# A change to a kernel

A Trainium2 kernel in Tile. Each change is traced through the code before it is run; then its result is given, and at the end why.

## The inputs

From the reference program:

~~~python
D_MODEL = 1024
BATCH = 1
SEQ = 512
DEPTH = 1
EPS = 1e-6
A_HEAD_DIM = 64
A_HEADS_PER_GROUP = 4
A_GROUPS = ((128, 1), (512, 4), (2048, 16))
A_HEADS = A_HEADS_PER_GROUP * len(A_GROUPS)
A_WIDTH = A_HEADS * A_HEAD_DIM
A_OUT = A_HEADS_PER_GROUP * A_HEAD_DIM
A_ROT_DIM = A_HEAD_DIM // 4
A_ROPE_THETA = 500000.0
B_HEADS = 8
B_NOPE = 64
B_ROPE = 32
B_QK = B_NOPE + B_ROPE
B_V = 64
B_Q_RANK = 512
B_KV_RANK = 256
B_ROPE_THETA = 10000.0
B_BLOCK = 128
B_OUT = B_HEADS * B_V
D_FF = 4 * D_MODEL
IN_A = 3 * A_WIDTH
IN_B = B_Q_RANK + B_KV_RANK + B_ROPE
IN_G = 2 * D_MODEL
IN_TOTAL = IN_A + IN_B + IN_G
CHUNK = 64
Q_BLOCK = 128
NEG_BIG = -1e30
EXP_CLIP = 60.0
D_MIX = D_MODEL
N_MIXERS = 4
GROUP_W = D_MIX // N_MIXERS
S5_CH = 16
S5_GROUPS = GROUP_W // S5_CH
S5_STATE = 64
S5_DT_MIN = 1e-3
S5_DT_MAX = 1e-1
HG_HEADS = 4
HG_DH = GROUP_W // HG_HEADS
FOX_HEADS = 4
FOX_DH = GROUP_W // FOX_HEADS
ML_HEADS = 4
ML_DH = GROUP_W // ML_HEADS
ML_CONV = 4
F32 = jnp.float32
def setup_inputs(seed=0):
    out = dict(first_inputs(seed))
    for name, value in second_inputs(seed + 1).items():
        if name != "x":
            out[name + "_2"] = value
    return out
def setup_inputs(seed=0):
    import zlib
    import numpy as np
    out = dict(_drawn_inputs(seed))
    spreads = {}
    factors = {'b_gate': 7.981,
     's5_lambda_re_2': 64.0,
     's5_c_re_2': 2.726,
     'mix_gain_2': 5.301,
     'ln_mix_pre_2': 3.481,
     'ln_mix_post_2': 4.694,
     'ln_ffn_pre_2': 4.369,
     'ln_ffn_post_2': 22.994,
     's5_b_re_2': 2.791,
     's5_b_im_2': 2.947,
     's5_c_im_2': 5.696}
    for name, (base, spread) in spreads.items():
        noise = np.random.default_rng([zlib.crc32(name.encode()), seed]).standard_normal(out[name].shape)
        drawn = base * np.exp(spread * noise) if base else spread * noise
        out[name] = jnp.asarray(drawn.astype(out[name].dtype))
    for name, factor in factors.items():
        out[name] = (out[name] * factor).astype(out[name].dtype)
    return out
~~~

## The kernel

This version passes the check below. Parts that the changes do not touch are left out, as marked.

~~~python
import math
from contextlib import ExitStack, contextmanager
import numpy as np
import concourse.bass as bass
import concourse.tile as tile
from concourse import mybir
from concourse._compat import with_exitstack
F32 = mybir.dt.float32
F32R = mybir.dt.float32r
BF16 = mybir.dt.bfloat16
U32 = mybir.dt.uint32
I32 = mybir.dt.int32
AF = mybir.ActivationFunctionType
OP = mybir.AluOpType
AX = mybir.AxisListType
D = 1024
T = 512
KD = D // 128
EPS = 1e-6
NEG = -1e30
# ... lines 21 to 24 left out
def _units():
# ... lines 26 to 29 left out
    for g in range(3):
        for nm in ("q", "k", "v"):
# ... lines 32 to 34 left out
            for h, (k0, n) in enumerate(TMK[len(c)]):
                u[f"A{nm}{g}", h] = ("w_in", rows(k0, n), c)
# ... lines 37 to 54 left out
    for m in range(8):
        for g, n in enumerate(FF1):
            u["ff2", m, g] = ("w_ff2", rows(sum(FF1[:g]), n), list(range(128 * m, 128 * m + 128)))
    for nm, c0 in (("s5u", 0), ("hq", 256), ("hf", 512), ("fq", 1280), ("fk", 1536), ("mq", 2052), ("mk", 2308)):
        for m in range(2):
            u[nm, m] = ("w_in_2", rows(0, 8), list(range(c0 + 128 * m, c0 + 128 * m + 128)))
    for nm, c0 in (("hi", 768), ("hg", 1024), ("fv", 1792), ("mv", 2564), ("mo", 2820)):
# ... lines 62 to 64 left out
        for h, (k0, n) in enumerate(TMK[len(c)]):
# ... lines 66 to 71 left out
    for m in range(8):
        for g, n in enumerate(FF2):
# ... lines 74 to 91 left out
def _perm(g):
    n = np.arange(T)
# ... lines 94 to 96 left out
def _rope(tok, theta, rot):
    half = rot // 2
    f = np.float32
    inv = f(theta) ** (-(np.arange(half, dtype=f) * f(2.0) / f(rot)))
# ... lines 101 to 103 left out
def _consts():
# ... lines 105 to 117 left out
    ms = [np.where(o, 0.0, NEG) for o in ok]
    c["mask"] = np.concatenate(ms, 1).astype(np.float32)
# ... lines 120 to 135 left out
def _hmasks():
# ... lines 137 to 139 left out
    for L in (1, 2, 4, 8, 16, 32):
        m.append((s // (2 * L) == t // (2 * L)) & ((s // L) % 2 == 0) & ((t // L) % 2 == 1))
    return np.concatenate(m, 1).astype(np.uint32)
def pack(inp):
# ... lines 144 to 155 left out
    for k, (o, n) in PV.items():
        pv[:, o:o + n] = inp[k].reshape(n, 128).T
    xT = np.ascontiguousarray(inp["x"].reshape(T, KD, 128).transpose(2, 1, 0))
# ... lines 159 to 173 left out
    put("d", np.ascontiguousarray(inp["s5_d_2"].reshape(8, 32).T))
    put("gb", np.broadcast_to(inp["gate_bias_2"][None, :], (128, 12)))
    put("conv", inp["mlstm_conv_w_2"].reshape(4, 4, 128).transpose(2, 1, 0))
    put("wglu", inp["s5_w_glu_2"].reshape(2, 128, 256).transpose(1, 0, 2))
    return {"xT": xT, "wp": wp, "pv": pv, "cst": np.ascontiguousarray(cst), "p2": p2, "hm": _hmasks()}
@with_exitstack
def program(ctx: ExitStack, tc: tile.TileContext, A, out):
    nc = tc.nc
# ... lines 182 to 188 stand in the diff
    psum = ctx.enter_context(tc.tile_pool(name="ps", bufs=1, space=bass.MemoryType.PSUM))
    dram = ctx.enter_context(tc.tile_pool(name="scr", bufs=1, space=bass.MemoryType.DRAM))
    class CTX:
        pass
    @contextmanager
    def phase(name, **bufs):
# ... lines 195 to 199 left out
    def u(nm="u", dt=F32, tag="u"):
        if tag in GLOBAL:
            return gpool.tile([128, 512], dt, name=nm, tag=tag, bufs=GLOBAL[tag])
        return CTX.up.tile([128, 512], dt, name=nm, tag=tag, bufs=CTX.bufs[tag])
    def acc():
        return psum.tile([128, 512], F32, name="acc", tag="acc", bufs=4)
    def mps():
        return psum.tile([128, 512], F32, name="mps", tag="mps", bufs=2)
    def ops():
        return psum.tile([128, 512], F32, name="ops", tag="ops", bufs=2)
    def small(n, nm="s", bufs=8, p=128):
        return CTX.sp.tile([p, n], F32, name=nm, tag=f"s{nm}", bufs=bufs)
    pv = cp.tile([128, NPV], F32, name="pv")
    nc.scalar.dma_start(out=pv, in_=A["pv"])
# ... lines 214 to 223 left out
    def wload(keys, pieces=1, between=None, eng=DVE):
        tiles = []
        for key in keys:
            _, r, c = UNITS[key]
            n = len(r) * len(c)
            new = lambda nm, dt, bufs: wpool.tile([128, 1024], dt, name=nm, tag=nm, bufs=bufs)[:, 0:n]
            tiles.append((new("wraw", F32, WB[0]), new("whi", F32R, WB[1]), new("wlo", F32R, WB[1]),
                          UOFF[key], n, len(r)))
        for p in range(pieces):
            cut = lambda n: slice(p * n // pieces, (p + 1) * n // pieces)
            for raw, hi, lo, o, n, nk in tiles:
                nc.sync.dma_start(out=raw[:, cut(n)],
                                  in_=A["wp"][o:o + 128 * n].rearrange("(p n) -> p n", p=128)[:, cut(n)])
# ... lines 237 to 244 left out
    def wunit(*key):
        return wload([key[0] if len(key) == 1 else key])[0]
    def ktiles(units, col=0, n=128):
        return [(hi[:, k, col:col + n], lo[:, k, col:col + n]) for hi, lo in units for k in range(hi.shape[1])]
    def wtile(keys, eng=DVE):
        return ktiles([wload([key], eng=eng)[0] for key in keys])
    def wrows(nm, n, eng=DVE):
        return ktiles([wload([(nm, h)], eng=eng)[0] for h in range(len(TMK[n]))], 0, n)
    def mm3(ps, w, x, first, last):
        PE.matmul(ps, lhsT=w[0], rhs=x[0], start=first, stop=False)
        PE.matmul(ps, lhsT=w[0], rhs=x[1], start=False, stop=False)
        PE.matmul(ps, lhsT=w[1], rhs=x[0], start=False, stop=last)
# ... lines 257 to 265 left out
    def last_pe():
        return next(i for i in reversed(nc.cur_bb.bb.instructions) if i.engine == mybir.EngineType.PE)
    ALL = slice(0, T)
    HALF = (slice(0, 256), slice(256, 512))
    def lin(ps, w, xs, ts=ALL, ks=None):
        n = len(xs)
        for k in ks or range(n):
            mm3(ps, w[k], (xs[k][0][:, ts], xs[k][1][:, ts]), k == 0, k == n - 1)
    def lin_fm(xs, keys, eng=DVE):
        ps = acc()
        lin(ps, wtile(keys, eng), xs)
        return ps
    @contextmanager
    def in_order(engine):
        ins = nc.cur_bb.bb.instructions
        mark = ins[-1]
        yield
        start = next(k for k in reversed(range(len(ins))) if ins[k] is mark) + 1
        prev = None
        for i in [i for i in ins[start:] if i.engine == engine]:
            if prev is not None:
                tc.add_manual_dep(i, prev.name, mybir.DependencyInfo(
                    mybir.DependencyClass.NoSync, mybir.DependencyReason.DATA), reason="in order")
            prev = i
    def woven(steps, hooks):
        with in_order(mybir.EngineType.PE):
            for i, st in enumerate(steps):
                st()
                if i + 1 in hooks:
                    hooks[i + 1]()
            for i in sorted(hooks):
                if i > len(steps):
                    hooks[i]()
    def layer(ms, keys, xs, sink, first=0, carry=None, last=0, post=None, nxt=None, ahead=(), late=None):
        n = len(xs)
        head, body, tail = ms[:first], ms[first:len(ms) - last], ms[len(ms) - last:]
# ... lines 302 to 327 stand in the diff
            if i < len(ahead):
# ... lines 329 to 335 stand in the diff
            pss = {m: acc() for m in tail}
            for m in tail:
                lin(pss[m][:, HALF[0]], ws[m], xs, HALF[0])
                sink(m, pss[m][:, HALF[0]], HALF[0])
            woven([mm(pss[m][:, HALF[1]], ws[m], k, HALF[1]) for m in tail for k in range(n)],
                  {3: lambda: post.sums(HALF[0]), 13: lambda: post.spread(HALF[0])})
            for m in tail:
                sink(m, pss[m][:, HALF[1]], HALF[1])
            post.apply(HALF[0], nxt)
    class Fill:
        def __init__(self, lag=1):
            self.plan, self.later = [], [None] * lag
        def __call__(self, n=1):
            for _ in range(n):
                f = None
                while self.plan:
                    f = next(self.plan[0], 0)
# ... lines 353 to 355 left out
                    self.plan.pop(0)
# ... lines 357 to 360 left out
    def lin_tm(ps, xs, pick, w, c0, n):
        K = len(xs)
        for k in range(K):
            wh, wl = w[k]
            xh, xl = pick(xs[k][0]), pick(xs[k][1])
            mm3(ps, (xh, xl), (wh[:, c0:c0 + n], wl[:, c0:c0 + n]), k == 0, k == K - 1)
    class SumSq:
        def __init__(self):
            self.t, self.seen, self.extra = None, set(), {}
        def add(self, src, ts=ALL, eng=None, keep=False):
# ... lines 371 to 373 left out
            if n == (0, T):
                if not self.seen:
                    self.seen = {(h.start, h.stop) for h in HALF}
                    ACT.activation(self.t, src, AF.Square)
                else:
                    for h in HALF:
# ... lines 380 to 390 left out
        def sums(self, picks=None, ts=ALL):
            ps = mps()
            if picks is None:
                parts = []
                for h in HALF:
                    if ts.start <= h.start < ts.stop:
                        for t in (0, 128):
                            parts.append([self.t[:, h.start + t:h.start + t + 128]] +
                                         [e[:, t:t + 128] for e in self.extra.get(h.start, ())])
            else:
                parts = [[p(self.t)] for p in picks]
            for i, p in enumerate(parts):
                for n, a in enumerate(p):
                    PE.matmul(ps[0:a.shape[1], i:i + 1], lhsT=a, rhs=ones[:, 0:1], start=(n == 0),
                              stop=(n == len(p) - 1))
            return ps[:, 0:len(parts)]
# ... lines 407 to 411 left out
        DVE.tensor_scalar(t.bitcast(I32), xh.bitcast(I32), 1, None, op0=OP.logical_shift_right)
# ... lines 413 to 418 left out
    def spread(r, n=4):
        ps = mps()
        for i in range(n):
            PE.matmul(ps[:, 128 * i:128 * i + 128], lhsT=r[:, i:i + 1].to_broadcast([128, 128]), rhs=ident,
                      start=True, stop=True)
        return ps
    class Post:
        def __init__(self, gk, old, new, pre=None):
            self.gk, self.old, self.new, self.pre, self.ss = gk, old, new, pre, SumSq()
            self.ys = [u("y", tag="h") for _ in range(8)]
        def sink(self, m, ps, ts, part=None):
            y = self.ys[m][:, ts]
            if part is None:
                ACT.copy(y, ps)
            else:
                DVE.tensor_tensor(y, ps, part, op=OP.add)
            self.ss.add(ps if part is None else y, ts, POOL, keep=(m == 7))
        def sums(self, ts):
            j0, n = ts.start // 128, (ts.stop - ts.start) // 128
            self.r = r = cp.tile([128, 4], F32, name="rpost", tag="rpost", bufs=4)[:, 0:n]
            sums = self.ss.sums(ts=ts)
            if self.pre is None:
                rsq(r, sums, D)
            else:
                p = self.pre[:, j0:j0 + n]
                q = cp.tile([128, 4], F32, name="rpost2", tag="rpost2", bufs=2)[:, 0:n]
                DVE.tensor_tensor(q, p, p, op=OP.mult)
                DVE.tensor_tensor(q, q, sums, op=OP.mult)
                rsq(r, q, D)
                DVE.tensor_tensor(r, r, p, op=OP.mult)
        def spread(self, ts):
            self.R = spread(self.r, 2)[:, 0:256]
        def apply(self, ts, nxt):
            ys = [y[:, ts] for y in self.ys]
            hs = []
            for m in (0, 4):
                h = gpool.tile([128, 4, 256], F32, name="hr", tag="hr", bufs=2)
                nc.sync.dma_start(out=h, in_=self.old[:, m:m + 4, ts])
                hs += [h[:, i] for i in range(4)]
            with in_order(mybir.EngineType.DVE):
                for m in range(10):
                    if m < 8:
                        DVE.tensor_tensor(ys[m], ys[m], self.R, op=OP.mult)
                    if 1 <= m < 9:
                        DVE.scalar_tensor_tensor(ys[m - 1], ys[m - 1], pvc(self.gk, m - 1), hs[m - 1],
                                                 op0=OP.mult, op1=OP.add)
                        if nxt is not None:
                            nxt.high(self.ys[m - 1], m - 1, ts)
                        else:
                            nc.sync.dma_start(out=self.new[:, m - 1, ts], in_=ys[m - 1])
                    if m >= 2 and nxt is not None:
                        nxt.low(self.ys[m - 2], m - 2, ts)
            if nxt is not None and ts.start:
                for m in range(8):
                    nc.sync.dma_start(out=self.new[:, m, :], in_=self.ys[m])
    class Pre:
        def __init__(self, gk):
            self.gk, self.ss = gk, SumSq()
            self.xs = [(u("xh", F32R, tag="xs"), u("xl", F32R, tag="xs")) for _ in range(KD)]
            self.r = cp.tile([128, 4], F32, name=f"r_{gk}")
            self.R = None
        def high(self, h, k, ts):
            ACT.activation(self.xs[k][0][:, ts], h[:, ts], AF.Copy, scale=pvc(self.gk, k))
            self.ss.add(h[:, ts], ts, POOL, keep=(k >= 6))
        def low(self, h, k, ts):
            hi, lo = self.xs[k]
            DVE.scalar_tensor_tensor(lo[:, ts], h[:, ts], pvc(self.gk, k), hi.bitcast(F32)[:, ts],
                                     op0=OP.mult, op1=OP.subtract)
        def rows(self):
            self.R = u("R")
        def sums(self, ts):
            rsq(self.r[:, ts.start // 128:ts.stop // 128], self.ss.sums(ts=ts), D)
        def spread(self, ts):
            ACT.copy(self.R[:, ts], spread(self.r[:, ts.start // 128:ts.stop // 128], 2)[:, 0:256])
    def rope(X, tab, rot, eng):
        m, h = X.shape[0:2]
        half = rot // 2
# ... lines 496 to 500 left out
        eng.tensor_tensor(t2[:, :, 0:half], X[:, :, half:rot], b(tab[:, rot:rot + half]), op=OP.mult)
        eng.tensor_tensor(t2[:, :, half:rot], X[:, :, 0:half], b(tab[:, rot + half:2 * rot]), op=OP.mult)
        eng.tensor_tensor(X, t1, t2, op=OP.add)
    def tokpick(g, j):
        if g == 0:
            return lambda a: a[:, 128 * j:128 * j + 128]
        return lambda a: a[:, j:T:4]
    def mix1(new):
# ... lines 509 to 514 left out
        xs = []
        ssx = SumSq()
        def inputs(p):
            for k in (2 * p, 2 * p + 1):
                nc.sync.dma_start(out=H[k], in_=A["xT"][:, k, :])
                xs.append(split(H[k], pvc("norm_mix_pre", k), tag="xs", nm="x"))
        NZ = 3
        ws = [ktiles([w]) for w in wload([("Bz", m) for m in range(NZ)], 4, inputs)]
        nc.sync.dma_start(out=cst, in_=A["cst"][:, 0:nr])
        nc.sync.dma_start(out=ropes, in_=A["cst"][:, nr:nm_])
        nc.gpsimd.dma_start(out=maskb, in_=A["cst"][:, nm_:nm_ + 768])
        POOL.tensor_copy(identb, ident)
        zp = [acc() for _ in range(NZ)]
        for k in range(KD):
            for m in range(NZ):
                mm3(zp[m], ws[m][k], xs[k], k == 0, k == KD - 1)
# ... lines 531 to 539 left out
        for m in range(NZ, 6):
            zsink(m, lin_fm(xs, [("Bz", m)]))
        def shpick(b):
            lo, hi = max(128 * b - 64, 0), min(128 * b + 64, T)
            return lambda a: a[:, lo:hi]
        picks = [tokpick(g, j) for g in range(2) for j in range(4)] + [shpick(b) for b in range(5)]
        rps = ssx.sums(picks)
# ... lines 547 to 550 left out
        RX = u("RX")
        ACT.copy(RX, spread(r_tm))
# ... lines 553 to 565 left out
        with in_order(mybir.EngineType.PE):
            gates, OA, OB = mixers1(xs, zs, r_tm, rho, RX, rp, maskb, shpick)
        mix = []
        for m in range(8):
# ... lines 570 to 573 left out
            pa, pb = acc(), acc()
# ... lines 575 to 579 left out
            POOL.tensor_tensor(ta, ta, tb, op=OP.add)
            mix.append(split(ta, 0.5, tag="g", nm="mx"))
        po = Post("norm_mix_post", A["xT"], new)
        pre = Pre("norm_mlp_pre")
        layer(list(range(8)), lambda m: [("out", m)], mix, po.sink, last=TAIL, post=po, nxt=pre)
        return po, pre
    def mixers1(xs, zs, r_tm, rho, RX, rp, maskb, shpick):
        fill = Fill(2)
        scr = dram.tile([3, T, 8], F32, name="scr")
        kpeT = u("kpeT")[0:32]
        QKV = {g: {} for g in range(3)}
        def proj_v(g):
# ... lines 592 to 594 left out
            for j in range(5 if g == 0 else 4):
                ps = acc()
                m = 64 if g == 0 and j in (0, 4) else 128
                lin_tm(ps[0:m, 0:n], xs, shpick(j) if g == 0 else tokpick(g, j), us, 0, n)
# ... lines 599 to 605 left out
                if g == 0:
                    kp = small(32, "kp", 3)
                    ACT.activation(kp[0:m], ps[0:m, 256:288], AF.Copy, scale=r_tm[0:m, rc:rc + 1])
                    rope(kp[0:m, None, :], rp("ropeS", j, 64)[0:m], 32, POOL)
# ... lines 610 to 614 left out
        def proj_qk(g, nm):
            us = wrows(f"A{nm}{g}", 256)
            res = QKV[g][nm] = [u(f"{nm}T", tag="g"), u(f"{nm}T", tag="g")]
            tps = {}
            for j in range(4):
                ps = acc()
                lin_tm(ps[:, 0:256], xs, tokpick(g, j), us, 0, 256)
# ... lines 622 to 625 left out
                rope(t.rearrange("p (h d) -> p h d", h=4)[:, :, 0:16], rp("ropeA", 4 * (g > 0) + j, 32), 16, POOL)
# ... lines 627 to 647 left out
        def rows_b():
            DVE.tensor_scalar(rq, rho[:, 0:4], sB, None, op0=OP.mult)
            ACT.copy(RK, spread(rho[:, 4:8]))
        def proj_qr():
            us = ktiles([wunit("uqr")], 0, 256)
            for j in range(4):
                ps = acc()
# ... lines 655 to 670 left out
        def proj_vb():
            us = ktiles([wunit("uv")], 0, 512)
            for j in range(4):
                ps = acc()
# ... lines 675 to 677 left out
        def proj_pair(p):
            w = wtile([("uq", p)])
            ps = acc()
# ... lines 681 to 687 left out
            w = wtile([("uk", p)])
            ps = acc()
# ... lines 690 to 698 left out
        class ItemA:
# ... lines 700 to 705 left out
            def blocks(self, j):
                if self.g:
                    return [(128 * j, 128, j)]
                lo, hi = max(128 * j - 64, 0), min(128 * j + 192, T)
# ... lines 710 to 713 left out
            def scores(self):
# ... lines 715 to 717 left out
                S, self.P = acc(), u("P")
                Sv, Pv = (self.view(x, 1)[:, :, :, 0, 0:W] for x in (S, self.P))
                for jj, j in enumerate(self.js):
# ... lines 721 to 729 left out
                for jj, j in enumerate(self.js):
# ... lines 731 to 737 left out
            def turn(self):
# ... lines 739 to 741 left out
                for jj, j in enumerate(self.js):
                    for a in range(2):
                        for b, (c0, w, _) in enumerate(self.blocks(j)):
# ... lines 745 to 749 left out
                else:
                    for b, (c0, w, _) in enumerate(self.blocks(self.j0)):
                        cpy(PTv[0:w, 0, :, b], tpv[0:w, 0, :, b])
            def out(self):
                g, jp, e = self.g, self.j0 // 2, self.e
                if (g, jp) not in pos:
                    pos[g, jp] = ops()
                po = pos[g, jp].rearrange("p (j h d) -> p j h d", j=2, h=4)
                PTv = self.view(self.PT, self.nb)
                for jj, j in enumerate(self.js):
                    for a in range(2):
                        h = 2 * a + e
                        for b, (c0, w, v) in enumerate(self.blocks(j)):
# ... lines 763 to 767 left out
        def weights_a():
# ... lines 769 to 771 left out
            for o, pat in enumerate(("(i p) e -> p i e", "(p i) e -> p i e")):
# ... lines 773 to 788 left out
            for (g, jp), o in OG.items():
                x = 4 * (g > 0) + 2 * jp
                ov = o.rearrange("p (j h d) -> p j h d", j=2, h=4)
                POOL.tensor_tensor(ov, ov, w[:, x:x + 2, g, :, None].to_broadcast([128, 2, 4, 64]), op=OP.mult)
        OA = []
        def combine_a():
            for a in range(2):
                ps = acc()
                for g in range(3):
                    for j in range(4):
                        dst = ps[:, 128 * j:128 * j + 128] if g == 0 else ps[:, j:T:4]
# ... lines 800 to 803 left out
        class ItemB:
            def __init__(self, p, i, e):
                self.p, self.i, self.e = p, i, e
            def scores(self):
# ... lines 808 to 810 left out
                S = acc()
# ... lines 812 to 824 left out
            def out(self):
                p, i, e = self.p, self.i, self.e
                if i == 0 and e == 0:
                    pos["b", p] = ops()
# ... lines 829 to 847 left out
        def gate(m, tag):
            w, ps = wtile([("G", m)]), acc()
            lin(ps, w, xs, ks=range(0, 4))
            yield
            lin(ps, w, xs, ks=range(4, 8))
            gt = gates[m] = u("gt", tag=tag)
            DVE.tensor_tensor(gt, ps, RX, op=OP.mult)
# ... lines 855 to 862 left out
        for g in range(3):
            fill.plan.extend([proj_v(g), proj_qk(g, "q"), proj_qk(g, "k")])
        fill.plan.extend([mixed([proj_qr(), proj_vb()], (0, 0, 1, 0, 1, 0, 1, 1)), proj_pair(0)] + [gate(m, "g") for m in order[0:2]])
# ... lines 866 to 875 left out
        for n in range(len(items) + 4):
            if n < len(items):
                if n >= 16 and (n - 16) % 8 == 0:
                    p = (n - 16) // 8
                    if p < 3:
                        fill.plan.append(proj_pair(p + 1))
                    else:
                        fill.plan.extend(gate(m, "z") for m in order[2:14])
# ... lines 884 to 902 left out
        fill.plan.extend(gate(m, "g") for m in order[14:16])
        while fill.plan:
            fill()
        return gates, OA, OB
    def groups(sizes, tiles, xs, sink, carry, down, hid, post, nxt, between=()):
# ... lines 908 to 910 left out
        for g, n in enumerate(sizes):
            ms = list(range(n0, n0 + n))
            todo = [x for m in ms[lead:] for x in tiles(m)]
            layer(todo, lambda key: [key], xs, sink, first=0 if g else HEAD, carry=carry)
            lead = 1 if g + 1 < len(sizes) else 0
            layer([x for m in range(n0 + n, n0 + n + lead) for x in tiles(m)], lambda key: [key], xs, sink)
# ... lines 917 to 919 left out
            layer(list(range(8)), lambda m: [down(m, g)], [hid[m] for m in ms],
                  lambda m, ps, ts: part(g, last, m, ps, ts), last=TAIL if last else 0, post=post, nxt=nxt)
            n0 += n
    def add_part(po):
        def sink(g, last, m, ps, ts):
            y = po.ys[m][:, ts]
            if g == 0:
                ACT.copy(y, ps)
            elif not last:
                DVE.tensor_tensor(y, ps, y, op=OP.add)
            else:
                po.sink(m, ps, ts, part=y)
        return sink
    def ffn1(carry, old, new, between):
        r2 = cp.tile([128, 4], F32, name="r2f")
        pre = carry[1]
        hid = {}
        def sink(key, ps, ts):
            m = key[1]
            if m not in hid:
                hid[m] = u("hidh", F32R, tag="hid"), u("hidl", F32R, tag="hid")
            hi, lo = (t[:, ts] for t in hid[m])
            a = u("relu")[:, ts]
            ACT.activation(a, ps, AF.Relu)
            ACT.activation(hi, a, AF.Square)
            POOL.tensor_tensor(a, a, a, op=OP.mult)
            DVE.tensor_tensor(lo, a, hi.bitcast(F32), op=OP.subtract)
        def stats():
            DVE.tensor_scalar(r2, pre.ss.sums(), 1.0 / D, EPS, op0=OP.mult, op1=OP.add)
# ... lines 949 to 952 left out
        groups(FF1, lambda m: [("ff1", m)], pre.xs, sink, carry, lambda m, g: ("ff2", m, g), hid, po, nxt,
               [stats] + between[1:])
        return po, nxt
    def cmul(re, im, ar, ai, br, bi, t, eng=POOL):
# ... lines 957 to 962 left out
    class S5:
        def scalars(self):
            n5 = P2OFF["gb"][0]
            self.p2 = p2 = CTX.cp.tile([128, n5], F32, name="p2")
            nc.scalar.dma_start(out=p2, in_=A["p2"][:, 0:n5])
# ... lines 968 to 1032 left out
        def maps(self, hb):
# ... lines 1034 to 1038 left out
            for t in VP + CP + [C0]:
                POOL.memset(t, 0.0)
            def pad(dst, i, src, neg=False):
                d = dst.rearrange("p (b i e q) -> p b i e q", b=4, i=4, e=2)
                for e in range(2):
                    r = slice(64 * e, 64 * e + 64)
                    POOL.tensor_scalar(d[r, :, i, e, :], src[r], -1.0 if neg else 1.0, 0.0, op0=OP.mult, op1=OP.add)
# ... lines 1046 to 1088 left out
            POOL.memset(self.TM[hb], 0.0)
# ... lines 1090 to 1093 left out
        def tables(self):
            f = lambda t: t.rearrange("p (b c) -> p b c", b=4)
            cur = self.ph[1]
            for hb in range(2):
                self.RH[hb] = u("rh", tag="g")
                for c in range(2):
                    self.CT[c][hb] = u("ct", tag="g")
                    POOL.memset(f(self.CT[c][hb])[:, :, 0:1], 1.0 - c)
                DVE.tensor_copy(f(self.RH[hb]), self.rho4[:, 4 * hb:4 * hb + 4, None].to_broadcast([128, 4, 128]))
                POOL.memset(f(self.RH[hb])[:, :, 0:1], 0.0)
            other = (self.nx(), self.nx())
            ts = [u("s5u", tag="s5") for _ in range(2)]
# ... lines 1106 to 1115 left out
    def mix2(carry, old, new, s5):
        o2, ow = P2OFF["gb"][0], P2OFF["wglu"][0]
        p2, wglu = CTX.cp.tile([128, ow - o2], F32, name="p2b"), u("wglu")
        nc.gpsimd.dma_start(out=p2, in_=A["p2"][:, o2:ow])
        nc.gpsimd.dma_start(out=wglu, in_=A["p2"][:, ow:ow + 512])
        causal = CTX.cp.tile([128, 128], BF16, name="causal")
        nc.gpsimd.dma_start(out=causal, in_=A["cst"][:, nm_ + 768:nm_ + 896])
        hm = u("hm", U32)[:, 0:448]
        nc.gpsimd.dma_start(out=hm, in_=A["hm"])
        one256 = CTX.cp.tile([128, 256], F32, name="one256")
        POOL.memset(one256, 1.0)
        def pc(k):
            o, n = P2OFF[k]
            return p2[:, o - o2:o - o2 + n]
        pre = carry[1]
        pre.rows()
        xs, rt, RX = pre.xs, pre.r, pre.R
        first = {}
        def first_sink(key, ps, ts):
# ... lines 1135 to 1141 stand in the diff
            Y, NC, ahead = mixers2(xs, rt, rh, RX, first, s5, p2, pc, wglu, causal, hm, one256)
        po, nxt = Post("ln_mix_post_2", old, new), Pre("ln_ffn_pre_2")
        layer(list(range(8)), lambda m: [("out2", m)], Y, po.sink, ahead=ahead, late=lambda: NC.end(1),
              last=TAIL, post=po, nxt=nxt)
        return po, nxt
    def mixers2(xs, rt, rh, RX, first, s5, p2, pc, wglu, causal, hm, one256):
        def fm(nm, m, sink, eng=DVE):
            w, ps = wtile([(nm, m)], eng), acc()
            lin(ps, w, xs, ks=range(0, 4))
            yield
            lin(ps, w, xs, ks=range(4, 8))
            sink(m, ps)
            yield
        def tm(nm, sink, n=256, eng=DVE):
            us = wrows(nm, n, eng)
            for j in range(4):
                ps = acc()
                lin_tm(ps[:, 0:n], xs, tokpick(0, j), us, 0, n)
                sink(j, ps)
                yield
        fill = Fill()
        plan = fill.plan
# ... lines 1164 to 1169 left out
        def two(nm, tag="u"):
# ... lines 1171 to 1174 left out
        ACTE = mybir.EngineType.Activation
        mark = last(ACTE)
        UB = []
        for mt in range(2):
            UB.append(u("ub", tag="h"))
            for b in range(4):
                for i in range(4):
                    (ACT.copy if i % 2 else DVE.tensor_copy)(f4(UB[mt])[32 * i:32 * i + 32, b, :],
                                                             first["s5u", mt][32 * b:32 * b + 32, i:T:4])
        def s5_in(hb):
            v = []
            for c in range(2):
                ps = ops()
# ... lines 1188 to 1197 left out
            POOL.tensor_tensor(t[0], t[0], t[1], op=OP.add)
            POOL.tensor_tensor(t[2], t[2], t[3], op=OP.subtract)
# ... lines 1200 to 1206 left out
            for x in X:
                POOL.memset(f4(x)[:, :, 0:1], 0.0)
            POOL.tensor_tensor(f4(X[0])[:, :, 1:128], f4(t[0])[:, :, 0:127], f4(t[2])[:, :, 0:127], op=OP.subtract)
            POOL.tensor_tensor(f4(X[1])[:, :, 1:128], f4(t[1])[:, :, 0:127], f4(t[3])[:, :, 0:127], op=OP.add)
            return X
        gf = []
        def s5_out(hb, X):
            ps = ops()
# ... lines 1215 to 1220 left out
            for b in range(4):
                for i in range(4):
                    ACT.activation(gf[hb][32 * b:32 * b + 32, i:T:4],
                                   ps[32 * i:32 * i + 32, 128 * b:128 * b + 128], AF.Gelu_apprx_tanh)
        ya, ssa = [], SumSq()
        def s5_glu():
            wg = wglu.rearrange("p (k n) -> p k n", k=2)
            for m in range(2):
                ps = ops()
# ... lines 1230 to 1236 left out
        def s5_norm():
            r = small(4, "r5", 1)
            rsq(r, ssa.sums(), 4 * 256)
            return r
        def s5_end(r):
            RA = spread(r)
# ... lines 1243 to 1249 left out
        def lower_bounds():
            lbt = CTX.cp.tile([128, 6], F32, name="lbt")
            lg = pvc("hgrn_lb_logits_2", 0, 2)
            DVE.tensor_tensor(lbt[:, 0:2], lg, lg, op=OP.subtract)
            ACT.activation(lbt[:, 0:2], lbt[:, 0:2], AF.Exp)
            DVE.reciprocal(lbt[:, 2:4], lbt[:, 0:2])
            DVE.tensor_tensor(lbt[:, 0:2], lbt[:, 0:2], lbt[:, 2:4], op=OP.mult)
            DVE.tensor_tensor(lbt[:, 2:4], lbt[:, 0:2], lbt[:, 0:2], op=OP.subtract)
            DVE.tensor_scalar(lbt[:, 2:4], lbt[:, 2:4], 0.0, None, op0=OP.max)
# ... lines 1259 to 1264 stand in the diff
            ACT.activation(l1, z, AF.Abs)
            ACT.activation(l1, l1, AF.Exp, scale=-1.0)
            ACT.activation(l1, l1, AF.Ln, bias=1.0)
            DVE.tensor_scalar(w, z, -1.0, 60.0, op0=OP.mult, op1=OP.min)
            ACT.activation(w, w, AF.Exp)
            ACT.activation(w, w, AF.Ln, scale=lb[:, m:m + 1], bias=1.0)
            POOL.tensor_tensor(w, w, l1, op=OP.subtract)
# ... lines 1272 to 1275 left out
            hk[m] = l1
            hf[m] = w
        def hscan(m, seg):
            b = u("hb")
            for t0 in range(0, T, seg):
                DVE.tensor_tensor_scan(b[:, t0:t0 + seg], one256[:, 0:seg], hf[m][:, t0:t0 + seg], 0.0,
                                       op0=OP.mult, op1=OP.add)
            return b
        def coarse(m):
            b64[m] = hscan(m, 64)
            for L in (256, 128, 64):
                n = T // (2 * L)
                v4 = lambda a: a.rearrange("p (n s l) -> p n s l", n=n, s=2)
                b = b64[m] if L == 64 else hscan(m, L)
                E = u("hE", tag="h") if L == 64 else b
                b4, e4 = v4(b), v4(E)
                end = CTX.sp.tile([128, 4], F32, name="end", tag="end", bufs=3)[:, 0:n]
                DVE.tensor_copy(end, b4[:, :, 0, L - 1])
                POOL.tensor_tensor(e4[:, :, 0], b4[:, :, 0], end[:, :, None].to_broadcast([128, n, L]),
                                   op=OP.subtract)
# ... lines 1296 to 1301 stand in the diff
            ACT.activation(HV[j], ps[:, 0:256], AF.Copy, scale=rt[:, j:j + 1])
            DVE.scalar_tensor_tensor(G[:, j, :], ps[:, 256:268], rt[:, j:j + 1], pc("gb"), op0=OP.mult, op1=OP.add)
        LS2 = CTX.cp.tile([128, 4, 12], F32, name="LS2")
        CB = CTX.cp.tile([128, 4, 8], F32, name="CB")
        EM = CTX.cp.tile([128, 4, 4], F32, name="EM")
        def gates_log():
            LS = CTX.cp.tile([128, 4, 12], F32, name="LS")
# ... lines 1309 to 1312 left out
        def gates_1():
# ... lines 1314 to 1319 left out
            POOL.memset(FC, 0.0)
# ... lines 1321 to 1335 left out
                PE.transpose(cps[0:4, 128 * i:128 * i + 128], CB[:, i, 0:4], ident)
            cs, cm = u("cs")[0:4], u("cm")[0:4]
            ACT.copy(cs, cps[0:4])
            DVE.tensor_tensor_scan(cm, cs, cs, 0.0, op0=OP.max, op1=OP.max)
            return cm
        def gates_3(cm):
            cmt = mps()
# ... lines 1343 to 1358 stand in the diff
                a, b = two("sg", "h")
                SGt.extend(a)
                SG.extend(b)
            th = u("hth")[:, 0:256]
            ACT.activation(th, ps[:, 0:256], AF.Tanh, scale=rh[:, j:j + 1])
            DVE.scalar_tensor_tensor(SG[j], th, 1.0, ps[:, 0:256], op0=OP.add, op1=OP.mult)
        def conv(half, lst):
            def sink(m, ps):
                z, y = u("cz", tag="g"), u("cy", tag="g")
                DVE.tensor_tensor(z, ps, RX, op=OP.mult)
                cw = lambda i: pc("conv")[:, 4 * (2 * half + m) + i:4 * (2 * half + m) + i + 1]
                ACT.activation(y, z, AF.Copy, scale=cw(3))
                for d in range(1, 4):
                    DVE.scalar_tensor_tensor(y[:, d:T], z[:, 0:T - d], cw(3 - d), y[:, d:T], op0=OP.mult, op1=OP.add)
                ACT.activation(z, y, AF.Tanh, scale=0.5)
                DVE.scalar_tensor_tensor(y, z, 1.0, y, op0=OP.add, op1=OP.mult)
                lst.append(y)
            return sink
        mq, mk = [], []
        MV = [CTX.sp.tile([128, 4, 65], F32, name="mv", tag="mv", bufs=4) for _ in range(4)]
        def mv_sink(j, ps):
            POOL.memset(MV[j][:, :, 64:65], 1.0)
# ... lines 1381 to 1383 left out
        def mo_sink(j, ps):
            if not SO:
                a, b = two("so")
                SOt.extend(a)
                SO.extend(b)
            ACT.activation(SO[j], ps[:, 0:256], AF.Tanh, scale=rh[:, j:j + 1])
        fqk = {}
        def fox_sink(nm):
            r1, r2, sg, sc = {"fq": (64, 96, 1.0, 0.125), "fk": (96, 64, -1.0, 1.0)}[nm]
            def sink(m, ps):
                for e in range(2):
                    h = 2 * m + e
                    rr = slice(64 * e, 64 * e + 64)
                    t = u("f" + nm, tag="g")
                    POOL.memset(t[64:97], 0.0)
                    DVE.scalar_tensor_tensor(t[0:64], ps[rr], sc, RX[rr], op0=OP.mult, op1=OP.mult)
                    ACT.activation(t[r1:r1 + 1], Frow[32 * h:32 * h + 1], AF.Copy, scale=sg)
                    POOL.memset(t[r2:r2 + 1], 1.0)
                    fqk[nm, h] = t
            return sink
        FV = []
        def fv_sink(j, ps):
            if not FV:
                FV.extend(two("fvv", "g")[1])
# ... lines 1408 to 1413 left out
        def s256_scores():
            ts = {}
            for e in range(2):
                rr = slice(64 * e, 64 * e + 64)
                for s in range(2):
                    ps = acc()
                    for m in range(2):
                        PE.matmul(ps[:, 256 * m:256 * m + 256], lhsT=EX[256, m][rr, 128 * s:128 * s + 128],
                                  rhs=EX[256, m][rr, 256:512], start=True, stop=True)
# ... lines 1423 to 1432 left out
        def s128_scores():
            ts = []
            for e in range(2):
                rr = slice(64 * e, 64 * e + 64)
                ps = acc()
                for m in range(2):
                    for n in range(2):
                        PE.matmul(ps[:, 256 * m + 128 * n:256 * m + 128 * n + 128],
                                  lhsT=EX[128, m][rr, 256 * n:256 * n + 128],
                                  rhs=EX[128, m][rr, 256 * n + 128:256 * n + 256], start=True, stop=True)
# ... lines 1443 to 1453 left out
        def s64_scores():
            for e in range(2):
                rr = slice(64 * e, 64 * e + 64)
                ps = acc()
                for m in range(2):
                    for j in range(4):
                        PE.matmul(ps[0:64, 256 * m + 64 * j:256 * m + 64 * j + 64],
                                  lhsT=EX[64, m][rr, 128 * j:128 * j + 64],
                                  rhs=EX[64, m][rr, 128 * j + 64:128 * j + 128], start=True, stop=True)
# ... lines 1463 to 1467 left out
        def diag_mm(ops_, mask):
            for e in range(2):
                rr = slice(64 * e, 64 * e + 64)
                ps = acc()
# ... lines 1472 to 1484 left out
        def level(L):
            o_ = []
            for m in range(2):
                n = T // (2 * L)
                E = u("hE", tag="h")
                v3 = lambda a: a.rearrange("p (n l) -> p n l", n=n)
                v4 = lambda a: a.rearrange("p (n s l) -> p n s l", n=n, s=2)
                ref = v4(b64[m])[:, :, 0, L - 1:L].to_broadcast([128, n, 2 * L])
                POOL.tensor_tensor(v3(E), v3(b64[m]), ref, op=OP.subtract)
                e4 = v4(E)
                ACT.activation(e4[:, :, 0], e4[:, :, 0], AF.Exp, scale=-1.0)
                ACT.activation(e4[:, :, 1], e4[:, :, 1], AF.Exp)
                DVE.tensor_tensor(e4[:, :, 0], e4[:, :, 0], v4(hk[m])[:, :, 0], op=OP.mult)
                DVE.tensor_tensor(e4[:, :, 1], e4[:, :, 1], v4(hq[m])[:, :, 1], op=OP.mult)
                o_.append((E, E))
            return o_
        class Headnorm:
# ... lines 1502 to 1519 left out
            def end(self, i):
# ... lines 1521 to 1525 left out
                for a in range(2):
                    g = pvc("mix_gain_2", self.gi + a)
                    hi, lo = (x[:, HALF[i]] for x in self.res[a])
# ... lines 1529 to 1537 left out
        def d_scores(h, ncm, blocks, ST):
            m, e = h // 2, h % 2
            rr = slice(64 * e, 64 * e + 64)
            for i in blocks:
                t0, n = 128 * i, T - 128 * i
                ps = acc()
                PE.matmul(ps[:, 0:n], lhsT=mk[m][rr, t0:t0 + 128], rhs=mq[m][rr, t0:T], start=True, stop=True)
                E = u("mE", tag="h" if i % 2 else "u")
# ... lines 1546 to 1548 left out
                if n > 128:
                    ACT.activation(E[:, 128:n], ncm[:, t0 + 128:T], AF.Exp, bias=c)
                DVE.scalar_tensor_tensor(E[:, 0:n], ps[:, 0:n], 0.125 * 0.25, E[:, 0:n], op0=OP.mult, op1=OP.mult)
                POOL.affine_select(out=E[:, 0:128], in_=E[:, 0:128], pattern=[[1, 128]], compare_op=OP.is_ge,
# ... lines 1553 to 1570 left out
        def c_scores(i, h, P, fl):
# ... lines 1572 to 1574 left out
            S = acc()
# ... lines 1576 to 1589 left out
        def c_out(i, h, PT, po):
            if h == 0:
                po[i] = ops()
            for kt in range(i + 1):
                PE.matmul(po[i][:, 64 * h:64 * h + 64], lhsT=PT[i, h][:, 128 * kt:128 * kt + 128],
                          rhs=FV[kt][:, 64 * h:64 * h + 64], start=(kt == 0), stop=(kt == i))
        def c_end(i, po, fl, FOj):
            DVE.reciprocal(fl[i], fl[i])
            DVE.tensor_tensor(FOj[i].rearrange("p (h d) -> p h d", h=4),
# ... lines 1599 to 1605 stand in the diff
        plan.extend([fm("fq", m, fox_sink("fq")) for m in range(2)] + [fm("fk", m, fox_sink("fk")) for m in range(2)])
        plan.append(tm("fv", fv_sink))
        fill(2)
        X0 = s5_in(0)
        with tc.issue_after(mark):
            sets = nc.scalar.preload_act_table_set("natural_log_exp_and_others")
        with tc.issue_after(sets.ins):
# ... lines 1613 to 1637 left out
        po = [ops(), ops()]
# ... lines 1639 to 1652 left out
        diag_mm([(hk[m], hq[m]) for m in range(2)], 0)
        for li, L in enumerate((1, 2, 4, 8, 16, 32)):
            fill(2 if li < 2 else 1)
            diag_mm(level(L), li + 1)
# ... lines 1657 to 1675 left out
        half = CTX.cp.tile([128, 4], F32, name="half")
        POOL.memset(half, 0.5)
        ncm = d_rows(0)
        fill(1)
        for n in range(5):
# ... lines 1681 to 1689 left out
            if n:
                if n % 2:
                    dpo = [ops(), ops()]
# ... lines 1693 to 1697 left out
        ND = Headnorm(MO, lambda o, i: DVE.scalar_tensor_tensor(o, SOt[i], 1.0, o, op0=OP.add, op1=OP.mult),
                      half, 6, "yd")
        ND.part(0)
        ND.part(1)
        while len(plan) > 1:
# ... lines 1703 to 1707 left out
        def out_ahead(m):
            w, ps = wtile([("out2", m)]), acc()
# ... lines 1710 to 1715 left out
        for n in range(len(items) + 4):
            if n < len(items):
                c_scores(*items[n], P, cfl)
            elif n == len(items):
                plan.extend(out_ahead(m) for m in range(4))
# ... lines 1721 to 1735 left out
        while plan:
            fill(1)
        return Y, NC, ahead
    def ffn2(carry, old, new):
        pre = carry[1]
        pre.rows()
        R = pre.R
        hid, sil = {}, {}
        def sink(key, ps, ts):
            nm, m = key
            if nm == "gate":
                if m not in sil:
                    sil[m] = u("sil")
                a = sil[m][:, ts]
                DVE.tensor_tensor(a, ps, R[:, ts], op=OP.mult)
                ACT.activation(a, a, AF.Silu)
                return
            if m not in hid:
                hid[m] = u("hidh", F32R, tag="g"), u("hidl", F32R, tag="g")
            hi, lo = (t[:, ts] for t in hid[m])
            a = sil[m][:, ts]
            DVE.tensor_tensor(a, a, ps, op=OP.mult)
            ACT.copy(hi, a)
            DVE.tensor_tensor(lo, a, hi.bitcast(F32), op=OP.subtract)
        po = Post("ln_ffn_post_2", old, new, pre.r)
        groups(FF2, lambda m: [("gate", m), ("up", m)], pre.xs, sink, carry, lambda m, g: ("down", m, g), hid, po, None)
        po.sums(HALF[1])
        po.spread(HALF[1])
        po.apply(HALF[1], None)
    hd = [dram.tile([128, KD, T], F32, name=f"hd{i}") for i in range(3)]
    with phase("m1", u=9, z=12):
        carry = mix1(hd[0])
    s5 = S5()
    with phase("f1", u=3, hid=14, s5=6):
        carry = ffn1(carry, hd[0], hd[1], [s5.scalars, lambda: s5.maps(0), lambda: s5.maps(1), s5.tables])
    with phase("m2", u=19):
        carry = mix2(carry, hd[1], hd[2], s5)
    with phase("f2", u=6):
        ffn2(carry, hd[2], out)
def kernel(**inputs):
# ... lines 1776 to 1781 left out
    o = nc.dram_tensor("out_0_dram", (128, KD, T), F32, kind="ExternalOutput").ap()
# ... lines 1783 to 1786 left out
    return np.ascontiguousarray(got.transpose(2, 1, 0).reshape(1, T, D))
~~~

## The check

Each version is built for the chip and then run in the instruction-level simulator with its race detector on. The run must end, and the outputs must be finite and agree with the reference within bounds. A version can fail by a data race, a semaphore race, a deadlock, NaN or inf, wrong values, a read of memory that it has not written, or a refusal by the build. The simulator fills memory that was never written with NaN and refuses most reads of bytes that still belong to an earlier tile. Tile gives a tile its slot at its first write; tiles of one tag take their slots in the order in which the code first writes them, while other ready work may be reordered; a deadlock over slots is found when the kernel is built. The race detector takes semaphore waits and drains, with what follows from them, as order. Queue order serves between TensorE's matmuls and transposes, except in the row-tile case below; on another engine it does not order a compute instruction's write after an earlier compute instruction's read, whatever the distance. It also counts as data races, when nothing orders them, two engines on one PSUM bank and 32-partition quadrant, reads included; two matmuls from different row tiles of one tiling mode into one bank and quadrant; and two Pool instructions in which different Q7 cores both read or both write the same 16 partitions, the cores being counted from each operand's start partition. A wait on an engine's compute instruction covers its earlier compute instructions. Most reads of SBUF or PSUM bytes last written under another tensor's name are refused, padding included.

## Change 1, to the kernel above

~~~diff
--- before.py
+++ after.py
@@ -182,7 +182,7 @@
     PE, ACT, DVE, POOL = nc.tensor, nc.scalar, nc.vector, nc.gpsimd
     GLOBAL = {"xs": 16, "h": 8, "g": 18}
     WB = (3, 5)
-    HEAD, TAIL = 3, 4
+    HEAD, TAIL = 6, 3
     cp = ctx.enter_context(tc.tile_pool(name="cst", bufs=1))
     wpool = ctx.enter_context(tc.tile_pool(name="w", bufs=1))
     gpool = ctx.enter_context(tc.tile_pool(name="glob", bufs=1))
@@ -302,26 +302,38 @@
         mm = lambda ps, w, k, ts: lambda: mm3(ps, w[k], (xs[k][0][:, ts], xs[k][1][:, ts]), k == 0, k == n - 1)
         if head:
             before, pre = carry
-            ws = {m: wtile(keys(m), POOL) for m in head}
-            pss = {m: acc() for m in head}
-            for h, ts in enumerate(HALF):
-                hooks = {6: lambda: before.sums(HALF[1]), 23: lambda: before.spread(HALF[1])}
-                if h:
-                    hooks = {3: lambda: pre.sums(HALF[0]), 13: lambda: pre.spread(HALF[0])} if pre.R else {}
-                woven([mm(pss[m][:, ts], ws[m], k, ts) for k in range(n) for m in head], hooks)
-                if not h:
-                    before.apply(HALF[1], pre)
-                if h or not pre.R:
-                    for m in head:
-                        sink(m, pss[m][:, HALF[0 if pre.R else h]], HALF[0 if pre.R else h])
-            if pre.R:
-                ps, w = ops(), wtile(keys(body[0]), POOL)
-                woven([mm(ps, w, k, ALL) for k in range(n)],
-                      {3: lambda: pre.sums(HALF[1]), 7: lambda: pre.spread(HALF[1])})
-                for m in head:
-                    sink(m, pss[m][:, HALF[1]], HALF[1])
-                sink(body[0], ps, ALL)
-                body = body[1:]
+            A, B = head[:len(head) // 2], head[len(head) // 2:]
+            half = lambda i: (ops if i in spare else acc)()[:, 0:256]
+            spare = (4, 5, 10, 11)
+            with in_order(mybir.EngineType.PE):
+                ps, ws = {}, {}
+                def run(ms, h, fresh, steps, hooks):
+                    for m in ms:
+                        if fresh:
+                            ws[m] = wtile(keys(m), POOL)
+                        ps[m, h] = half(len(ps))
+                    for i, (k, m) in enumerate(steps):
+                        mm(ps[m, h], ws[m], k, HALF[h])()
+                        if i + 1 in hooks:
+                            hooks[i + 1]()
+                def sinks(ms, h):
+                    for m in ms:
+                        sink(m, ps[m, h], HALF[h])
+                by_k = lambda ms: [(k, m) for k in range(n) for m in ms]
+                by_m = lambda ms: [(k, m) for m in ms for k in range(n)]
+                run(A, 0, True, by_k(A), {2: lambda: before.sums(HALF[1]), 20: lambda: before.spread(HALF[1])})
+                before.apply(HALF[1], pre)
+                if not pre.R:
+                    sinks(A, 0)
+                run(B, 0, True, by_m(B), {3: lambda: pre.sums(HALF[0]), 13: lambda: pre.spread(HALF[0])}
+                    if pre.R else {})
+                sinks(A + B if pre.R else B, 0)
+                run(B, 1, False, by_k(B), {})
+                if not pre.R:
+                    sinks(B, 1)
+                run(A, 1, True, by_m(A), {3: lambda: pre.sums(HALF[1]), 13: lambda: pre.spread(HALF[1])}
+                    if pre.R else {})
+                sinks(B + A if pre.R else A, 1)
         if late is not None:
             late()
         for i, m in enumerate(body):
@@ -329,7 +341,7 @@
                 ps, w = ahead[i]
                 lin(ps, w, xs, ks=range(n - 2, n))
             else:
-                ps = lin_fm(xs, keys(m), POOL if head and i < 2 else DVE)
+                ps = lin_fm(xs, keys(m))
             sink(m, ps, ALL)
         if tail:
             ws = {m: wtile(keys(m)) for m in tail}
@@ -1135,7 +1147,8 @@
             if key not in first:
                 first[key] = u(key[0])
             DVE.tensor_tensor(first[key][:, ts], ps, RX[:, ts], op=OP.mult)
-        layer([("s5u", 0), ("s5u", 1), ("hf", 0), ("hf", 1)], lambda key: [key], xs, first_sink, first=3, carry=carry)
+        layer([(nm, m) for nm in ("s5u", "hf", "hq") for m in range(2)], lambda key: [key], xs, first_sink,
+              first=HEAD, carry=carry)
         rh = CTX.cp.tile([128, 4], F32, name="rh2")
         DVE.tensor_scalar(rh, rt, 0.5, None, op0=OP.mult)
         with in_order(mybir.EngineType.PE):
@@ -1259,6 +1272,7 @@
             DVE.tensor_scalar(lbt[:, 4:6], lbt[:, 2:4], -1.0, 1.0, op0=OP.mult, op1=OP.add)
             return lbt[:, 2:4], lbt[:, 4:6]
         hk, hf, b64, EX = [None] * 2, [None] * 2, [None] * 2, {}
+        hq = [first["hq", m] for m in range(2)]
         def decay(m):
             z = first["hf", m]
             l1, w = u("hl1"), u("hw")
@@ -1296,6 +1310,8 @@
                 ACT.activation(e4[:, :, 0], e4[:, :, 0], AF.Exp, scale=-1.0)
                 ACT.activation(e4[:, :, 1], b4[:, :, 1], AF.Exp)
                 EX[L, m] = E
+                DVE.tensor_tensor(e4[:, :, 0], e4[:, :, 0], v4(hk[m])[:, :, 0], op=OP.mult)
+                DVE.tensor_tensor(e4[:, :, 1], e4[:, :, 1], v4(hq[m])[:, :, 1], op=OP.mult)
         G = CTX.cp.tile([128, 4, 12], F32, name="G")
         _, HV = two("hv", "g")
         def hi_sink(j, ps):
@@ -1343,16 +1359,6 @@
             for i in range(4):
                 PE.transpose(cmt[:, 4 * i:4 * i + 4], cm[:, 128 * i:128 * i + 128], ident[0:4, 0:4])
             DVE.tensor_tensor(EM, cmt[:, 0:16].rearrange("p (i h) -> p i h", i=4), CB[:, :, 4:8], op=OP.add)
-        hq = [None, None]
-        def hq_sink(m, ps):
-            hq[m] = u("hq")
-            DVE.tensor_tensor(hq[m], ps, RX, op=OP.mult)
-            for L in (256, 128, 64):
-                n = T // (2 * L)
-                e4 = EX[L, m].rearrange("p (n s l) -> p n s l", n=n, s=2)
-                v4 = lambda a: a.rearrange("p (n s l) -> p n s l", n=n, s=2)
-                DVE.tensor_tensor(e4[:, :, 0], e4[:, :, 0], v4(hk[m])[:, :, 0], op=OP.mult)
-                DVE.tensor_tensor(e4[:, :, 1], e4[:, :, 1], v4(hq[m])[:, :, 1], op=OP.mult)
         SG, SGt = [], []
         def hg_sink(j, ps):
             if not SG:
@@ -1599,7 +1605,6 @@
                               po[i][:, 0:256].rearrange("p (h d) -> p h d", h=4),
                               fl[i][:, :, None].to_broadcast([128, 4, 64]), op=OP.mult)
         plan.append(tm("hi", hi_sink, 268, POOL))
-        plan.extend(fm("hq", m, hq_sink, POOL) for m in range(2))
         plan.append(tm("hg", hg_sink, 256, POOL))
         plan.extend([fm("mq", m, conv(0, mq)) for m in range(2)] + [fm("mk", m, conv(1, mk)) for m in range(2)])
         plan.extend([tm("mv", mv_sink), tm("mo", mo_sink)])
~~~

### Trace

1. The hunks in diff order.
- Constants: `HEAD, TAIL` go from 3, 4 to 6, 3.
- `layer` head: two sets `A` and `B`, one PSUM tile per (unit, half) from tags `acc` (4) or `ops` (2), weights through `whi`/`wlo` (5) and `wraw` (3), reordered sinks.
- `layer` body: the POOL split for early body units is dropped.
- `mix2`: the first layer now has six units (`s5u`, `hf`, `hq`, two each), `first=HEAD`.
- `mixers2`: `hq` comes from `first`.
- `coarse`: two DVE multiplies into `e4` are added.
- `hq_sink` and its `plan.extend` are removed.

2. TAIL = 3. In the last layers `body` is units 0..4 and `tail` is 5..7. In `mix2`, `ahead` has four entries (`out_ahead(m) for m in range(4)`). Trips i = 0..3 take `ahead[i]`, and i = 4 falls to `lin_fm`, whose `acc()` reuses the slot freed by `sink` of unit 0. The tail holds 3 `acc` slots and 3 `whi` slots, one fewer of each than before. The tail weave has 8·3 = 24 steps with K = 8, so hooks 3 and 13 fire. It closes.

3. Head PSUM. `ps[m, h] = half(len(ps))` evaluates the right side first. A half 0 takes indices 0,1,2 (acc 0,1,2). B half 0 takes 3 (acc 3), 4, 5 (ops 0, 1). B half 1 takes 6,7,8 (acc 0,1,2). A half 1 takes 9 (acc 3), 10, 11 (ops). Does B half 1 wait on a sink that cannot run? With `pre.R`, `sinks(A + B ..., 0)` stands before `run(B, 1, ...)` and needs only R of half 0, written by the `pre.spread(HALF[0])` hook at step 13 of the 24 of `run(B, 0)`. No cycle. Each (unit, half) has its own bank, so a `start` clears no other open group.

4. Head weights. A takes `whi` 0,1,2 and B takes 3,4,0. Slot 0 is free once A[0] half 0 is finished, which is earlier in the PE order. The reload of A takes 1,2,3, and slot 3 frees after B[0] half 1, also earlier. `ws[m]` is overwritten only after its first tile's last use. No cycle.

5. `mps`: `before.sums` slot 0, `before.spread` slot 1, `pre.sums(HALF[0])` slot 0, `pre.spread(HALF[0])` whichever slot is free. For a slot the last waits at most for the DVE multiplies by `self.R` in `before.apply(HALF[1], pre)`, which depend on no later matmul. `xs` half 1 is written by that `apply` before `run(B, 1)` reads it. Closed.

6. Sinks without R (`ffn1`): the order is A0, B0, B1, A1. The sink writes `hid[m]` by half and touches only its own unit. Any order serves.

7. Sinks with R in `mix2`: `sinks(B + A, 1)` runs hf1, hq0, hq1, s5u0, s5u1, hf0. `first[key]` is independent per key, and RX half 1 is written by the hook `13: lambda: pre.spread(HALF[1])` before it. Closed.

8. Sinks with R in `ffn2`. There `pre.rows()` makes `pre.R` true and the tile list is `[("gate", m), ("up", m)]`. `todo` comes from `for m in ms[lead:] for x in tiles(m)`. The start value of `lead` and the sizes in FF2 are on left-out lines. `hid` here uses tag `g` with 18 slots, two tiles per unit. With a start at m = 0 and at least three units in the first group, the head is gate0, up0, gate1, up1, gate2, up2. Then `head[:len(head) // 2]` gives A = gate0, up0, gate1 and B = up1, gate2, up2. Unit 1 is split between the sets.

9. Half 0: `sinks(A + B, 0)` runs gate0, up0, gate1, up1, gate2, up2. Gate1 makes `sil[1] = u("sil")` and writes columns 0:256 before up1 reads them. Correct.

10. Half 1: does up1 find its gate? `sinks(B + A if pre.R else A, 1)` begins with ("up", 1). Its branch takes `a = sil[m][:, ts]` with m = 1, ts = 256:512, and issues `DVE.tensor_tensor(a, a, ps, op=OP.mult)`. The only writes of `sil[1][:, 256:512]` are `DVE.tensor_tensor(a, ps, R[:, ts], ...)` and the Silu in the gate branch, and for ("gate", 1) those are issued last, as A's third member. `sil[1]` exists, so Python raises nothing. At this point only its columns 0:256 have been written, by half 0.

11. Could scheduling rescue it? Dependencies follow code order. The up1 read has no earlier writer, and the later gate1 write becomes a write after that read, so it is held behind. The read meets bytes not written under this tile's name: NaN if fresh, or an earlier tile's bytes, which are refused. The other pairs hold: gate2 precedes up2 inside B and gate0 precedes up0 inside A. The previous head ran gate0, up0, gate1 and then `body[0]` = up1 over half 1, so the fault comes with the B-first order.

12. How far does this depend on the hidden FF2? A first group of two units gives A = gate0, up0 and B = gate1, up1, which would keep each gate before its up. One unit gives A = gate0, B = up0, which fails too. Any size of three or more fails.

13. `coarse`: `v4(hk[m])` needs `hk[m]`, set in `decay(m)` beside `hf[m]`, which `hscan` already reads. For L = 256, 128, 64, `e4` holds both exponentials before the multiplies. `v4(hq[m])` is [128, n, 2, L] from a 512-column tile. All are SBUF operands starting at partition 0, legal on DVE. The reads of `EX` in `s256_scores` see completed products.

14. Tag `u` in m2 (19 slots): two hq tiles are first written earlier than before. In `coarse`, the printed live tiles are wglu, hm, R, hk 2, hf 2, four coarse E tiles, b64 2, hq 2, at most 15, against at most 13 earlier. Other `u` users sit on left-out lines, so the total cannot be formed. The left-out call order of `coarse` is likewise not settled, though nothing printed forms a cycle.

15. Weighing. PSUM banks, weight slots, hooks and the moved hq products close. The slot pressure in m2 is possible but unshown, and would appear as a deadlock at build. The half-1 sink of ("up", 1) reads `sil[1][:, 256:512]` before ("gate", 1) writes it, on every schedule, given a first FF2 group of three or more. The forecast is a read of memory not written under that tile, in `ffn2`.

Verdict before the run: it reads memory that it has not written, or goes out of bounds (chance of passing: 5 in 100).

### Result

The version read memory that it had not written, or went out of bounds.

~~~text
RuntimeError: Attempt to read data for sbuf tensor sil_11757 (id: 1516) accessed memory that's potentially conflicting with
  - so_9706 (line 203, id: 1248)
  - ych_10618 (line 203, id: 1336)
~~~

## Trying a fix

Step 10 found this fault. The refused tile `sil_11757` (id 1516) is the one `("up", 1)` reads before `("gate", 1)` writes half 1; `so_9706` (id 1248) and `ych_10618` (id 1336) are earlier owners of those bytes. The sinks need list order.

~~~diff
--- before.py
+++ after.py
@@ -334,5 +334,5 @@
                 run(A, 1, True, by_m(A), {3: lambda: pre.sums(HALF[1]), 13: lambda: pre.spread(HALF[1])}
                     if pre.R else {})
-                sinks(B + A if pre.R else A, 1)
+                sinks(A + B if pre.R else A, 1)
         if late is not None:
             late()
~~~

In `A + B` every gate precedes its up over half 1, as it already does over half 0, so each `sil` column is written before it is read. All six half-1 PSUM tiles are filled before any of these sinks, and no matmul of the head waits for one, so the order adds no slot cycle and no tile. The `first` keys of `mix2` are independent. What remains is a fault later in `ffn2` that the refusal hid; that seems small. Chance of passing: 91 in 100.

The patched version passed the check.

The run confirms that the order `A + B` removes the refusal; the patched version was not run on a chip. The patch cures the fault: each gate is sunk before its up over half 1. It gives up draining B first, in `mix2` too, where the keys are independent. Cutting `head` between pairs is another place. The message does not say which `sil` tile `sil_11757` is; reading it as unit 1's rests on left-out FF2 sizes.

## Why change 1 failed

The stated check refuses most reads of bytes that still belong to an earlier tile, and a tile's name covers only the columns already written under it, so a half-written `sil` tile is safe only over that half. The old head was safe because it sank `head` in list order and then `body[0]`, with gate before up over each half. A chip would be harmed too, by the code (not run): up 1 would multiply stale bytes into `hid[1]`, and the later gate write would not mend them.

The trace in hindsight. The forecast was right, and by the real cause. Step 10 decided it; steps 8 and 9 supplied the split and the covered columns. Step 11 left two outcomes, NaN or another tile's bytes; the message settles the second. One detail of step 10 is false: it calls the gate branch's two instructions "the only writes of `sil[1][:, 256:512]`", but the up branch's multiply writes those columns too, in place. That write comes with the faulty read, so the conclusion stands. Steps 8 and 12 rested on the left-out FF2 sizes and starting `lead`; the result agrees with a split pair but does not print the sizes. Step 14's doubt about slots of tag `u` in the mixer phase is settled: the failing version was built and ran, and the patched version keeps the same early `hq` tiles.

To carry over. When a change splits a list of units into sets and drains them in another order, check every sink that reads a tile another unit's sink writes, for each half separately, and check whether the cut falls inside such a pair.
